# A change to a kernel

A Trainium2 kernel in raw Bass for eight cores. Each change is traced through the code before it is run; then its result is given, and at the end why.

## The inputs

From the reference program:

~~~python
D_MODEL = 1024
BATCH = 1
SEQ = 512
DEPTH = 2
CHUNK = 64
EPS = 1e-6
N_A_LAYERS = DEPTH // 2
N_B_LAYERS = DEPTH - N_A_LAYERS
SSM_EXPAND = 2
D_INNER = SSM_EXPAND * D_MODEL
SSM_HEAD_DIM = 64
N_SSM_HEADS = D_INNER // SSM_HEAD_DIM
N_SSM_GROUPS = 8
HEADS_PER_GROUP = N_SSM_HEADS // N_SSM_GROUPS
D_STATE = 128
SSM_CONV = 4
D_CONV_CH = D_INNER + 2 * N_SSM_GROUPS * D_STATE
D_IN_PROJ = D_INNER + D_CONV_CH + N_SSM_HEADS
ATT_HEAD_DIM = 64
N_Q_HEADS = D_MODEL // ATT_HEAD_DIM
N_KV_HEADS = 4
Q_PER_KV = N_Q_HEADS // N_KV_HEADS
Q_DIM = N_Q_HEADS * ATT_HEAD_DIM
KV_DIM = N_KV_HEADS * ATT_HEAD_DIM
WINDOW = 128
WINDOW_CHUNKS = WINDOW // CHUNK
D_FF = 2816
FFN_CONV = 3
kernel_name = "yoco_mamba2_swa_sink_convffn"
~~~

The reference program's inputs, by name, type and shape, before any split over the cores:

~~~text
x: float32 [1, 512, 1024]
a_norm_pre: float32 [1, 1024]
a_in_proj: float32 [1, 1024, 6176]
a_conv_w: float32 [1, 4, 4096]
a_conv_b: float32 [1, 4096]
a_dt_bias: float32 [1, 32]
a_a_log: float32 [1, 32]
a_d_skip: float32 [1, 32]
a_gate_norm: float32 [1, 2048]
a_out_proj: float32 [1, 2048, 1024]
a_norm_post: float32 [1, 1024]
kv_norm: float32 [1024]
w_kv: float32 [1024, 512]
b_kv: float32 [512]
b_norm_pre: float32 [1, 1024]
w_q: float32 [1, 1024, 1024]
b_q: float32 [1, 1024]
sinks: float32 [1, 16]
w_o: float32 [1, 1024, 1024]
b_o: float32 [1, 1024]
b_norm_post: float32 [1, 1024]
f_norm_pre: float32 [2, 1024]
f_up: float32 [2, 1024, 5632]
f_conv_w: float32 [2, 3, 5632]
f_conv_b: float32 [2, 5632]
f_down: float32 [2, 2816, 1024]
f_norm_post: float32 [2, 1024]
~~~

## The kernel

This version passes the check below. Parts that the changes do not touch are left out, as marked.

~~~python
from contextlib import ExitStack
import numpy as np
import concourse.bass as bass
from concourse import mybir
from concourse.alu_op_type import AluOpType as ALU
F32, F32R = mybir.dt.float32, mybir.dt.float32r
ACT = mybir.ActivationFunctionType
AX_X = mybir.AxisListType.X
EXP_SET = "natural_log_exp_and_others"
P = 128
CORES = 8
DM, SEQ, EPS = 1024, 512, 1e-6
KT = DM // P
# ... lines 14 to 17 left out
FT = DFF // P
CH = 64
# ... lines 20 to 23 left out
OUT = CH
NQ = OUT + 2
PAD = P - NQ
NV = 3 * CH
NU = NV + 2
HALO = 4
NC_ = NU + HALO
W0, WC0, V0, Q0T = SEQ - NU, SEQ - NC_, SEQ - NV, SEQ - NQ
L2 = 3 * SC - W0
CS0 = 2 * SC - 1
NCS, CW = SEQ - CS0, W0 - CS0
OUT_K = DI // P
GROUP_SLABS = 6
N_IN = NG * GROUP_SLABS
OUT0 = N_IN
# ... lines 39 to 57 stand in the diff
    if _n == MORE0:
        _order = [RING + i for i in range(MORE)] + _order
    _place = _order.pop(0)
    _held = [m for m in range(_n) if PLACES[m][0] == _place]
    PLACES.append((_place, _held[-1] if _held else None, len(_held) + 1))
    _order.append(_place)
_cols, _n = {}, 0
for _name, _count in (("a_pre", KT), ("a_conv", 4 * 32), ("a_convb", 32), ("a_gate", OUT_K), ("a_post", KT),
                      ("kvn", KT), ("b_kv", 4), ("b_pre", KT), ("b_q", KT), ("b_o", KT), ("b_post", KT),
                      ("f_pre", 2 * KT), ("f_conv", 2 * 3 * 2 * FT), ("f_convb", 2 * 2 * FT), ("f_post", 2 * KT)):
# ... lines 68 to 76 left out
class Steps:
# ... lines 78 to 84 left out
    def link(self, ins):
        self.done(ins)
        self.wait()
# ... lines 88 to 90 left out
def col(k, name, i):
    return k.par[:, COL[name] + i:COL[name] + i + 1]
def sp_program(k, sp):
    def slab(n):
        place, before, _ = PLACES[n]
        if before is not None and split_order(before) is not None:
            sp.wait_ge(*k.lo_ready(before))
        elif before is not None:
            sp.wait_ge(k.slab_used, before + 1)
        elif n == MORE0:
            sp.wait_ge(k.slab_used, N_IN)
        sp.dma_start(k.raw[place], k.d_slabs[n * P:(n + 1) * P, :]).then_inc(k.raw_loaded[place], 16)
# ... lines 103 to 108 left out
    slab(0)
    x_tiles(1, 2)
    slab(1)
    x_tiles(3, 4)
    slab(2)
# ... lines 114 to 120 left out
    for n in range(3, U0):
        slab(n)
# ... lines 123 to 125 left out
    sp.dma_start(k.rows[:, :], k.d_rows.to_broadcast([OUT, DM])).then_inc(k.late_loaded, 16)
    for n in range(U0, N_SLABS):
        slab(n)
# ... lines 129 to 133 left out
def pool_program(k, pool):
    pool.memset(k.ones[:, :], 1.0).then_inc(k.ones_set, 1)
    pool.wait_ge(k.ones_set, 1)
    pool.affine_select(out=k.ident[:, :], in_=k.ones[:, :], compare_op=ALU.is_equal, fill=0.0,
# ... lines 138 to 147 left out
    pool.wait_ge(k.slab_used, U0)
    pool.memset(k.o2[:, :, NQ:P], 0.0).then_inc(k.padded, 1)
    pool.memset(k.hs1[:, :, NQ:P], 0.0).then_inc(k.padded, 1)
    add_squares(0, NU)
    add_squares(1, NV)
# ... lines 153 to 156 left out
def pe_program(k, pe):
    ps = k.ps
# ... lines 159 to 161 left out
    def full(n, c, bank):
        wh, wl = parts(n, c)
        pe.matmul(ps[:, bank, :], wh, k.hs[:, c, 0, :], start=(c == 0), stop=False)
        pe.matmul(ps[:, bank, :], wh, k.hs[:, c, 1, :], start=False, stop=False)
        return pe.matmul(ps[:, bank, :], wl, k.hs[:, c, 0, :], start=False, stop=(c == KT - 1))
    def window(n, c, bank):
# ... lines 168 to 170 left out
        return pe.matmul(ps[:, bank, 0:src.shape[1]], weights(n, c), src, start=(c == 0), stop=(c == KT - 1))
    def slab_ready(n):
        if split_order(n) is not None:
            pe.wait_ge(*k.lo_ready(n))
        else:
            place, _, held = PLACES[n]
            pe.wait_ge(k.raw_loaded[place], 16 * held)
    def weights(n, c, w=P):
        return k.raw[PLACES[n][0]][:, c * w:(c + 1) * w]
    def slab(n, bank, block):
        slab_ready(n)
        for c in range(KT):
            last = block(n, c, bank)
        last.then_inc(k.slab_used, 1)
    def first_slabs(jobs, parts_done, base, also=None, skew=0, lead=0):
        for step in range(KT + lead + skew * (len(jobs) - 1)):
            if step < KT:
                pe.wait_ge(parts_done, base + step + 1)
            if also:
                also(step)
            for j, (n, bank, block) in enumerate(jobs):
                c = step - lead - skew * j
                if not 0 <= c < KT:
                    continue
                if c == 0:
                    slab_ready(n)
                last = block(n, c, bank)
                if c == KT - 1:
                    last.then_inc(k.slab_used, 1)
    pe.wait_ge(k.ones_set, 1)
    pe.wait_ge(k.consts_ready, 2)
    def keep_clock(n, bank=7, at=0):
        for _ in range(n):
            last = pe.matmul(ps[:, bank, at:at + P], k.ones[:, :], k.ones[:, :], start=True, stop=True)
        return last
    def ssd_1(g):
# ... lines 207 to 213 left out
        for j in range(2):
            for c in range(4):
                t = slice(c * SC, (c + 1) * SC)
                last = pe.transpose(ps[:, 5 + j, t], k.xt[p][:, j, t], k.ident[:, :])
            last.then_inc(k.xtok_ready, 1)
        pe.wait_ge(k.xbc_done, g * 4 + 3)
        for c in range(3):
            t = slice(c * SC, (c + 1) * SC)
            last = pe.transpose(ps[:, 7, t], k.bt[p][:, t], k.ident[:, :])
# ... lines 223 to 244 left out
    def ssd_4(g):
        pe.wait_ge(k.state_done, g + 1)
        for j, bank in enumerate((7, 4)):
            for c, t in enumerate((slice(0, L2), slice(L2, NU))):
                last = pe.matmul(ps[:, bank, t], k.hst[:, c, j * P:(j + 1) * P], k.ct[g % 2][:, t], start=True, stop=True)
# ... lines 250 to 253 left out
    def token_columns():
        pe.wait_ge(k.dtw_done, 1)
        for c in range(4):
            for i, src in enumerate((k.dt_, k.cs, k.dtw)):
                last = pe.transpose(ps[:, 4, c * 96 + i * NH:c * 96 + (i + 1) * NH], src[:, c * SC:(c + 1) * SC], k.ident[0:NH, 0:NH])
        last.then_inc(k.tok_ready, 1)
    def in_proj_group(G):
        g = G - 1
        for j in range(GROUP_SLABS if G < NG else 2):
            n = G * GROUP_SLABS - 2 + j
            if n < GROUP_SLABS:
                slab(n, FIRST_BANKS[n], window)
# ... lines 266 to 274 left out
            slab(n, j % 3, window if j in (0, 1, 5) else full)
# ... lines 276 to 287 left out
    def with_first_slabs(step):
        if step < KT:
            w = slice(step * NH, (step + 1) * NH)
            if step == 0:
                pe.wait_ge(k.wdt_lo_done, 1)
            pe.matmul(ps[0:NH, 3, :], k.wdt_hi[:, w], k.hs[:, step, 0, :], start=(step == 0), stop=False)
            pe.matmul(ps[0:NH, 3, :], k.wdt_hi[:, w], k.hs[:, step, 1, :], start=False, stop=False)
            last = pe.matmul(ps[0:NH, 3, :], k.wdt_lo[:, w], k.hs[:, step, 0, :], start=False, stop=(step == KT - 1))
        if step == KT - 1:
            last.then_inc(k.dt_ready, 1)
        if step == SUM_STEP:
            pe.wait_ge(k.sq_added, KT)
            pe.matmul(ps[:, 6, :], k.ones[:, :], k.acc[:, :], start=True, stop=True).then_inc(k.sums_ready, 1)
    keep_clock(WARM[0])
    first_slabs([(j, FIRST_BANKS[j], full) for j in range(3)], k.lo_part_done, 0, with_first_slabs, 2, 1)
    slab(3, FIRST_BANKS[3], window)
    for G in range(1, NG + 1):
        in_proj_group(G)
    def out_part(kk, *ms):
        for m in ms:
            last = pe.matmul(ps[:, m, 0:NU], weights(OUT0 + kk, m), k.yn[:, kk, :], start=(kk == 0), stop=False)
        return last
    def slab_rows(n, src, width, start=False, order=range(KT), free={}):
        slab_ready(n)
        for m in order:
            if m in free:
                pe.wait_ge(k.u_done, free[m])
            last = pe.matmul(ps[:, m, 0:width], weights(n, m), src, start=start, stop=False)
        last.then_inc(k.slab_used, 1)
    def tail_rows(n, srcs, width):
        for j in range(2):
            slab_ready(n + j)
        for m in range(KT):
            for j in range(2):
                last = pe.matmul(ps[:, m, 0:width], weights(n + j, m), srcs[j], start=False, stop=(j == 1))
                if m == KT - 1 and j == 0:
                    last.then_inc(k.slab_used, 1)
            last.then_inc(k.mix_ready if m < KT - 1 else k.slab_used, 1)
    pe.wait_ge(k.xbc_scaled, 4 * NG)
    for kk in range(EARLY):
        slab_ready(OUT0 + kk)
        pe.wait_ge(k.yn_done, kk + 1)
        out_part(kk, 2)
    keep_clock(WARM[3], 4)
# ... lines 332 to 346 left out
    for kk in range(EARLY):
        out_part(kk, 3).then_inc(k.slab_used, 1)
# ... lines 349 to 358 left out
    def pre_squares(t, width):
        pe.wait_ge(k.bsq_added, t * (KT - 1) + KT - 1)
        pe.matmul(ps[:, 7, 0:width], k.ones[:, :], k.stream_sums[:, 0:width], start=True, stop=True).then_inc(k.sq_summed, 1)
    post_squares(0, NU)
    keep_clock(WARM[1], 7, 256).then_inc(k.warmed, 1)
    up = lambda n, c, bank: pe.matmul(ps[:, bank, 0:NU], weights(n, c), k.hs0[:, c, :], start=(c == 0), stop=(c == KT - 1))
    first_slabs([(U0 + j, j, up) for j in range(4)], k.part_done, 0, lambda step: step == KT and pre_squares(0, NU), 1)
    for p in range(2, FT):
        if p >= 3:
            pe.wait_ge(k.u_done, p - 2)
        for v in range(2):
            slab(U0 + 2 * p + v, 2 * (p % 3) + v, up)
    last_up = [2 * (p % 3) + v for p in range(FT - 3, FT) for v in range(2)]
    for kk in range(FT - 2):
        pe.wait_ge(k.f_prod_done, kk + 1)
        if kk == 0:
            slab_rows(D0, k.f0[:, 0, :], NV, True, (6, 7, *last_up), {last_up[2 * i]: FT - 2 + i for i in range(3)})
        else:
            slab_rows(D0 + kk, k.f0[:, kk, :], NV)
    pe.wait_ge(k.f_prod_done, FT)
    tail_rows(D0 + FT - 2, [k.f0[:, FT - 2 + j, :] for j in range(2)], NV)
# ... lines 380 to 428 stand in the diff
        for t in range(4):
            c = slice(t * NQ, (t + 1) * NQ)
            pe.transpose(ps[:, a, c], k.probs[u][:, t, 0:P], k.ident[0:NQ, 0:NQ])
            last = pe.transpose(ps[0:CH, b, c], k.probs[u][:, t, P:NV], k.ident[0:NQ, 0:NQ])
        last.then_inc(k.pt_ready, 1)
    def mix_values(u):
        kt, h = u // 2, u % 2
        pe.wait_ge(k.pta_done, u + 1)
        pe.wait_ge(k.ptb_done[kt], h + 1)
# ... lines 438 to 453 stand in the diff
                                 start=(j == 0), stop=(j == 3))
                if m == KT - 1:
# ... lines 456 to 472 stand in the diff
            last = pe.matmul(ps[:, bank, 0:NQ], k.ones[:, :], k.sqs[:, c, 0:NQ], start=(c == 0), stop=(c == KT - 1))
        if half:
            last.then_inc(k.sq1_summed, 1)
    sum_squares(k.osq_done, 0, 7)
    keep_clock(WARM[2], 2)
    sum_squares(k.osq_done, 1, 7)
    keep_clock(WARM[2], 2)
    for ct in range(CT1):
        if ct >= 3:
            pe.wait_ge(k.u1_done, ct - 2)
        for i in range(4):
            n = U1 + 4 * ct + i
            slab_ready(n)
            for c in range(KT):
                if n == U1 and c % 4 == 0:
                    pe.wait_ge(k.hs1_done, c // 4 + 1)
                last = pe.matmul(ps[:, ct % 3, i * P:(i + 1) * P], weights(n, c), k.hs1[:, c, :], start=(c == 0), stop=(c == KT - 1))
            last.then_inc(k.slab_used, 1)
# ... lines 491 to 493 left out
    def down_pair(p, ct):
        for e in range(2):
            last = pe.matmul(ps[OUT * e:OUT * e + OUT, 4 + ct, :], k.f1[:, 2 * p + e, :], weights(D1 + 2 * p + e, ct, 512),
                             start=(p == 0), stop=(p == FT // 2 - 1))
            if ct:
                last.then_inc(k.slab_used, 1)
        return last
    def pair_ready(p):
        pe.wait_ge(k.f1_prod_done, p + 1)
        slab_ready(D1 + 2 * p)
        slab_ready(D1 + 2 * p + 1)
    for p in range((FT - LATE) // 2):
        if p == 2:
            for c in range(KT):
                last = pe.transpose(ps[0:OUT, 6 + c // 4, (c % 4) * P:(c % 4 + 1) * P], k.h1[:, c, 2:NQ], k.ident[:, :])
# ... lines 509 to 519 left out
def act_program(k, act):
    ps = k.ps
    own = Steps(act, k.act_own)
    def high(G, j):
        n, i = G * GROUP_SLABS + j, 3 * G + j
        if i >= HALVES:
            act.wait_ge(k.slab_used, (i - HALVES) // 3 * GROUP_SLABS + (i - HALVES) % 3 + 1)
        place, _, held = PLACES[n]
        act.wait_ge(k.raw_loaded[place], 16 * held)
        act.activation(k.whi[i % HALVES][:, :], k.raw[place], ACT.Copy).then_inc(k.hi_act, 1)
    def rsqrt(out, src, scale=1.0 / DM):
        n = src.shape[0]
        own.link(act.activation(out, src, ACT.Ln, bias=k.eps[0:n, :], scale=scale))
        return act.activation(out, out, ACT.Exp, scale=-0.5)
# ... lines 534 to 536 left out
    for c in range(KT):
        act.wait_ge(k.x_loaded[c], 16)
        act.activation(k.hs[:, c, 0, :], k.h[:, c, :], ACT.Copy, scale=col(k, "a_pre", c)).then_inc(k.hi_part_done, 1)
        if c == 0:
            act.wait_ge(k.wdt_loaded, 16)
            act.activation(k.wdt_hi[:, :], k.wdt[:, :], ACT.Copy).then_inc(k.wdt_hi_done, 1)
# ... lines 543 to 551 left out
    rsqrt(k.rpre[:, :], ps[:, 6, :]).then_inc(k.rstd_done, 1)
    def softplus_steps():
# ... lines 554 to 556 left out
        own.link(act.activation(k.dtx[:, :], k.dta[:, :], ACT.Identity, bias=k.hpar[:, 0:1]))
        own.link(act.activation(k.dta[:, :], k.dtx[:, :], ACT.Abs))
        act.activation(k.dte[:, :], k.dta[:, :], ACT.Exp, scale=-1.0).then_inc(k.dt_exp, 1)
# ... lines 560 to 562 left out
        own.link(act.activation(k.dtl[:, :], k.dtu[:, :], ACT.Ln))
        act.activation(k.dtr[:, :], k.dtl[:, :], ACT.Exp, scale=-1.0).then_inc(k.dt_exp, 1)
    def decay_sums():
        act.wait_ge(k.cs_done, 4)
        act.dma_start(k.d_cs, k.cs[:, :]).then_inc(k.cs_stored, 16)
        for c in range(4):
            t = slice(c * SC, (c + 1) * SC)
            act.activation(k.dtw[:, t], k.cs[:, t], ACT.Exp, scale=-1.0, bias=k.cs[:, (c + 1) * SC - 1:(c + 1) * SC]).then_inc(k.dt_exp, 1)
    def load_cs(g):
        if g >= 2:
            act.wait_ge(k.ydiag_ready, g - 1)
        rows = k.d_cs[g * HG:(g + 1) * HG, CS0:SEQ].rearrange("(o h) t -> o h t", o=1)
        act.dma_start(k.csb[g % 2][:, :, :], rows.to_broadcast([P, HG, NCS])).then_inc(k.cs_loaded[g % 2], 16)
    def tap0(G, i):
# ... lines 577 to 581 left out
        act.activation(dst, src, ACT.Identity, bias=col(k, "a_convb", tile), scale=col(k, "a_conv", 3 * 32 + tile)).then_inc(k.tap0_done, 1)
# ... lines 583 to 598 left out
    def decays(g):
# ... lines 600 to 602 left out
        for hh in range(HG):
            h = g * HG + hh
            for c, t in ((2, slice(CW, CW + L2)), (3, slice(CW + L2, NCS))):
                own.done(act.activation(k.csb[g % 2][:, hh, t], k.csb[g % 2][:, hh, t], ACT.Relu,
                                        bias=k.tok[:, c * 96 + NH + h:c * 96 + NH + h + 1], scale=-1.0))
        for j in range(2):
            act.wait_ge(k.act_own, own.n - (0 if j else HG))
            m = k.csb[g % 2][:, 2 * j:2 * j + 2, CW:NCS]
            act.activation(m, m, ACT.Exp, scale=-1.0).then_inc(k.l_done, 1)
    def b_tokens(g):
# ... lines 613 to 615 left out
        act.activation(k.btok[:, :, :], ps[:, 7, 0:3 * SC].rearrange("p (c n) -> p c n", c=3), ACT.Copy).then_inc(k.btok_done, 1)
    def gate_copy(g):
# ... lines 618 to 620 left out
        act.activation(k.grstd[:, :], ps[:, 3, 0:NU], ACT.Copy).then_inc(k.gate_copied, 1)
    def gate_rstd(g):
        act.wait_ge(k.gate_copied, g + 1)
        rsqrt(k.grstd[:, :], k.grstd[:, :], scale=1.0 / (DI // NG)).then_inc(k.gate_rstd_done, 1)
# ... lines 625 to 687 left out
    def mix_squares(t, end, width):
        for m in range(KT):
            if m < KT - 1:
                act.wait_ge(k.mix_ready, (KT - 1) * t + m + 1)
            else:
                act.wait_ge(k.slab_used, end)
            act.activation(k.sqs[:, m, 0:width], ps[:, m, 0:width], ACT.Square).then_inc(k.bsq_done, 1)
        act.wait_ge(k.sq_summed, 2 * t + 1)
        rsqrt(k.rpost[:, 0:width], ps[:, 0, 256:256 + width]).then_inc(k.rstd_done, 1)
    def next_parts(t, name, off, dst, h0, width):
# ... lines 698 to 703 stand in the diff
    mix_squares(0, U0, NU)
    next_parts(0, "f_pre", 0, k.hs0, W0, NU)
    for p in range(FT):
        q = p % 2
        act.wait_ge(k.u_done, p + 1)
        if p >= 2:
            act.wait_ge(k.f_prod_done, p - 1)
        for v in range(2):
            tile = p + v * FT
            act.activation(k.cv[q][:, v, :], k.u[q][:, v, 2:NU], ACT.Identity, bias=col(k, "f_convb", tile),
                           scale=col(k, "f_conv", 2 * 2 * FT + tile)).then_inc(k.ftap0_done, 1)
        act.wait_ge(k.fconv_done, 2 * p + 1)
        act.activation(k.cv[q][:, 0, :], k.cv[q][:, 0, :], ACT.Silu).then_inc(k.fsilu_done, 1)
# ... lines 717 to 731 stand in the diff
            act.activation(k.probs[u][:, i, :], k.probs[u][:, i, :], ACT.Exp, bias=k.nmax[u][:, i:i + 1],
                           scale=CH ** -0.5, accum_out=k.psum_[u][:, i:i + 1])
        act.activation(k.esink[u][:, :], k.dsink[u][:, :], ACT.Exp).then_inc(k.exp_done, 1)
    def probs_by_keys(u):
        act.wait_ge(k.pt_ready, u + 1)
        if u < 2:
            act.activation(k.ptb[u][:, :, :].rearrange("p i q -> p (i q)"), ps[0:CH, VALUE_BANKS[u][1], 0:4 * NQ], ACT.Copy).then_inc(k.ptb_done[0], 1)
        if u >= 2:
            act.wait_ge(k.o_ready, u - 1)
# ... lines 741 to 749 stand in the diff
    exp_scores(2)
    exp_scores(3)
    probs_by_keys(2)
    probs_by_keys(3)
    o_copy(1)
    for half in range(2):
        act.wait_ge(k.mixt_done, half + 1)
        act.activation(k.sqs[:, 4 * half:4 * half + 4, 0:NQ], k.mixt[:, 4 * half:4 * half + 4, :], ACT.Square).then_inc(k.osq_done, 1)
    act.wait_ge(k.sq1_summed, 1)
# ... lines 759 to 764 left out
    for ct in range(CT1):
# ... lines 766 to 769 left out
        for i in range(4):
            tile = 2 * ct + i % 2 + (i // 2) * FT
            last = act.activation(k.cv1[q][:, i, :], k.u1[q][:, i, 2:NQ], ACT.Identity,
                                  bias=col(k, "f_convb", 2 * FT + tile), scale=col(k, "f_conv", (3 + 2) * 2 * FT + tile))
# ... lines 774 to 777 left out
    def low_half(half):
        if half == 0:
            act.wait_ge(k.down_ready, 1)
        else:
            act.wait_ge(k.slab_used, N_SLABS)
        act.activation(k.lowd[:, half, :], ps[OUT:2 * OUT, 4 + half, :], ACT.Copy).then_inc(k.lowd_done, 1)
# ... lines 784 to 792 left out
def dve_program(k, dve):
    ps = k.ps
    own = Steps(dve, k.dve_own)
    dve.memset(k.eps[:, :], EPS).then_inc(k.eps_set, 1)
    dve.wait_ge(k.scales_loaded, 16)
    for c in range(KT):
        dve.wait_ge(k.hi_part_done, c + 1)
        dve.scalar_tensor_tensor(out=k.hs[:, c, 1, :], in0=k.h[:, c, :], scalar=col(k, "a_pre", c), in1=k.hs[:, c, 0, :],
                                 op0=ALU.mult, op1=ALU.subtract).then_inc(k.lo_part_done, 1)
# ... lines 802 to 813 left out
    for c in range(KT):
        dve.wait_ge(k.x_loaded[c], 16)
        dve.tensor_scalar(k.hw[:, c, :], k.h[:, c, WC0:SEQ], col(k, "a_pre", c), None, ALU.mult).then_inc(k.window_done, 1)
    dve.wait_ge(k.par_loaded, 16)
    dve.wait_ge(k.rstd_done, 1)
    def scale_xbc(G, i):
        dve.wait_ge(k.slab_used, G * GROUP_SLABS + i + 1)
# ... lines 821 to 823 left out
        bank = (2, 0, 1, 2)[i] if G else FIRST_BANKS[i]
        if i == 3:
            if G:
                dve.wait_ge(k.z_scaled, G * 2)
            dve.tensor_tensor(k.xbc[1][:, 0:NC_], ps[:, bank, 0:NC_], k.rpre[:, WC0:SEQ], ALU.mult).then_inc(k.xbc_scaled, 1)
        else:
            dve.tensor_tensor(k.xbc[i % 2][:, :], ps[:, bank, :], k.rpre[:, :], ALU.mult).then_inc(k.xbc_scaled, 1)
    def conv(G, i):
# ... lines 832 to 835 left out
        for s in (1, 2, 3):
            src, dst = (u[:, HALO - s:NC_ - s], acc[:, 0:NU]) if i == 3 else (u[:, 0:SEQ - s], acc[:, s:SEQ])
            ins = dve.scalar_tensor_tensor(out=dst, in0=src, scalar=col(k, "a_conv", (3 - s) * 32 + tile), in1=dst,
                                           op0=ALU.mult, op1=ALU.add)
            if s < 3:
                own.link(ins)
            else:
                ins.then_inc(k.conv_done, 1)
    def scale_z(g, j):
        dve.wait_ge(k.slab_used, g * GROUP_SLABS + GROUP_SLABS - 1 + j)
        if g:
            dve.wait_ge(k.y_done, g * 2)
        bank = j if g else FIRST_BANKS[4 + j]
        dve.tensor_tensor(k.sz[:, j, :], ps[:, bank, 0:NU], k.rpre[:, W0:SEQ], ALU.mult).then_inc(k.z_scaled, 1)
# ... lines 850 to 852 left out
    def dt_steps():
        dve.wait_ge(k.dt_ready, 1)
        dve.tensor_tensor(k.dta[:, :], ps[0:NH, 3, :], k.rpre[0:NH, :], ALU.mult).then_inc(k.dt_scaled, 1)
# ... lines 856 to 861 left out
        own.link(dve.tensor_scalar(k.dta[:, :], k.dtu[:, :], -1.0, None, ALU.add))
        own.link(dve.tensor_tensor(k.dte[:, :], k.dte[:, :], k.dta[:, :], ALU.subtract))
    def decay_steps():
        dve.wait_ge(k.dt_exp, 3)
        own.link(dve.tensor_tensor(k.dte[:, :], k.dte[:, :], k.dtr[:, :], ALU.mult))
        own.link(dve.tensor_tensor(k.dte[:, :], k.dte[:, :], k.dtl[:, :], ALU.add))
        own.link(dve.scalar_tensor_tensor(out=k.dt_[:, :], in0=k.dtx[:, :], scalar=0.0, in1=k.dte[:, :], op0=ALU.max, op1=ALU.add))
        own.link(dve.tensor_tensor(k.dt_[:, :], k.dt_[:, :], k.dtmask[:, :], ALU.mult))
        own.link(dve.tensor_scalar(k.dta[:, :], k.dt_[:, :], k.aneg[:, :], -1.0, ALU.mult, ALU.mult))
        for c in range(4):
            t = slice(c * SC, (c + 1) * SC)
            dve.tensor_tensor_scan(out=k.cs[:, t], data0=k.ones[0:NH, :], data1=k.dta[:, t], initial=0.0,
                                   op0=ALU.mult, op1=ALU.add).then_inc(k.cs_done, 1)
    def dt_columns():
        dve.wait_ge(k.dt_exp, 7)
        dve.wait_ge(k.cs_done, 4)
        dve.tensor_tensor(k.dtw[:, :], k.dtw[:, :], k.dt_[:, :], ALU.mult).then_inc(k.dtw_done, 1)
# ... lines 879 to 883 left out
    def ssd_1(g):
# ... lines 885 to 887 left out
        dve.tensor_tensor(k.cbm[:, 0:L2], ps[:, 3, 0:L2], k.tri[:, SC - L2:SC], ALU.mult)
        dve.tensor_tensor(k.cbm[:, L2:NU], ps[:, 3, L2:NU], k.tri[:, :], ALU.mult).then_inc(k.cbm_done, 1)
    def x_tokens(g):
        if g:
            dve.wait_ge(k.ydiag_ready, g)
        for j in range(2):
            dve.wait_ge(k.xtok_ready, g * 2 + j + 1)
            for dst, i, c0, n in ((k.xdt, 0, 2, 2), (k.xdd, 2, 0, 3)):
                h0 = g * HG + 2 * j
                w = tokv[:, c0:c0 + n, i, h0:h0 + 2].rearrange("p c (h o) -> p c h o", o=1)
                dve.tensor_tensor(dst[:, :, j * P:(j + 1) * P].rearrange("p c (h d) -> p c h d", h=2),
                                  ps[:, 5 + j, c0 * SC:(c0 + n) * SC].rearrange("p (c h d) -> p c h d", c=n, h=2),
                                  w.to_broadcast([P, n, 2, 64]), ALU.mult).then_inc(k.xtok_done, 1)
    def ssd_2(g):
        dve.wait_ge(k.cbm_done, g + 1)
        for j in range(2):
            dve.wait_ge(k.l_done, g * 2 + j + 1)
            m = k.csb[g % 2][:, 2 * j:2 * j + 2, CW:NCS]
            dve.tensor_tensor(m, m, mid(k.cbm[:, :], 2), ALU.mult).then_inc(k.m_done, 1)
    def ssd_3(g):
# ... lines 908 to 911 left out
        for c in (1, 2):
            w = k.dec[g % 2][:, :, c - 1:c].to_broadcast([P, HG, 64])
            before = ps[:, 4, 0:256] if c == 1 else k.hst[:, 0, :]
            own.link(dve.tensor_tensor(k.htmp[:, :].rearrange("p (h d) -> p h d", h=HG),
                                       before.rearrange("p (h d) -> p h d", h=HG), w, ALU.mult))
            added = ps[:, 4, 256:512] if c == 1 else ps[:, 3, 0:256]
            ins = dve.tensor_tensor(k.hst[:, c - 1, :], k.htmp[:, :], added, ALU.add)
            if c == 1:
                own.link(ins)
            else:
                ins.then_inc(k.state_done, 1)
    def ssd_4(g):
        dve.wait_ge(k.ydiag_ready, g + 1)
        for j in range(2):
            tile = g * 2 + j
            own.link(dve.scalar_tensor_tensor(out=k.yt[j][:, :], in0=k.xt[g % 2][:, j, W0:SEQ], scalar=k.dskip[:, tile:tile + 1],
                                              in1=ps[:, 5 + j, 0:NU], op0=ALU.mult, op1=ALU.add))
            if j == 0:
                dve.wait_ge(k.yoff_ready, g + 1)
            own.link(dve.tensor_tensor(k.yo, ps[:, (7, 4)[j], 0:NU], k.e2[g % 2][:, j, :], ALU.mult))
            own.link(dve.tensor_tensor(k.yt[j][:, :], k.yt[j][:, :], k.yo, ALU.add))
            if j == 0:
                dve.wait_ge(k.z_done, g * 2 + 2)
            dve.tensor_tensor(k.yg[:, tile % 4, :], k.yt[j][:, :], k.sz[:, j, :], ALU.mult).then_inc(k.y_done, 1)
# ... lines 936 to 938 left out
    def norm_y(g):
        dve.wait_ge(k.gate_rstd_done, g + 1)
        for tile in (2 * g, 2 * g + 1):
            dve.scalar_tensor_tensor(out=k.yn[:, tile, :], in0=k.yg[:, tile % 4, :], scalar=col(k, "a_gate", tile),
                                     in1=k.grstd[:, :], op0=ALU.mult, op1=ALU.mult).then_inc(k.yn_done, 1)
# ... lines 944 to 996 left out
    def boundary(t, w_post, off, h0, width):
        dve.wait_ge(k.rstd_done, 2 + 2 * t)
        def scaled(c):
            if c == KT - 1:
                dve.wait_ge(k.warmed, t + 1)
            own.done(dve.scalar_tensor_tensor(out=k.mix[:, c, 0:width], in0=ps[:, c, 0:width], scalar=col(k, w_post, off + c),
                                              in1=k.rpost[:, 0:width], op0=ALU.mult, op1=ALU.mult))
        scaled(0)
        for c in range(KT):
            own.wait()
            dve.tensor_tensor(k.h[:, c, h0:SEQ], k.h[:, c, h0:SEQ], k.mix[:, c, 0:width], ALU.add).then_inc(k.h_done, 1)
# ... lines 1008 to 1011 left out
    def f_product(p):
# ... lines 1013 to 1015 left out
        dve.tensor_tensor(k.f0[:, p, :], k.cv[q][:, 0, :], k.cv[q][:, 1, :], ALU.mult).then_inc(k.f_prod_done, 1)
    for p in range(FT):
        q, b = p % 2, 2 * (p % 3)
        dve.wait_ge(k.slab_used, U0 + 2 * p + 2)
        dve.tensor_tensor(k.u[q][:, :, :], ps[:, b:b + 2, 0:NU], mid(k.rpre[:, 0:NU], 2), ALU.mult).then_inc(k.u_done, 1)
# ... lines 1021 to 1023 left out
        for s in (1, 2):
            for v in range(2):
# ... lines 1026 to 1029 left out
                w = col(k, "f_conv", (2 - s) * 2 * FT + p + v * FT)
                ins = dve.scalar_tensor_tensor(out=k.cv[q][:, v, :], in0=k.u[q][:, v, 2 - s:NU - s], scalar=w, in1=k.cv[q][:, v, :],
                                               op0=ALU.mult, op1=ALU.add)
                if s == 1:
                    own.done(ins)
                else:
                    ins.then_inc(k.fconv_done, 1)
    f_product(FT - 1)
    dve.wait_ge(k.late_loaded, 16 * 4)
    own.link(dve.tensor_scalar(k.nsink[:, :], k.nsink[:, :], -1.0, None, ALU.mult))
# ... lines 1040 to 1055 stand in the diff
            r = slice(64 * h, 64 * h + 64)
            dve.tensor_tensor(k.qz[r, 4 * kt:4 * kt + 4, h, :], k.qs[r, :, :], b[r, :, :].to_broadcast([64, 4, NQ]), ALU.add).then_inc(k.qz_done, 1)
    def masked_max(u):
        dve.wait_ge(k.scores_ready, u + 1)
        kt, h = u // 2, u % 2
        for i, bank in enumerate(SCORE_BANKS[u]):
            own.done(dve.tensor_tensor(k.probs[u][:, 2 * i:2 * i + 2, :], ps[0:NQ, bank, 0:2 * NV].rearrange("p (i t) -> p i t", i=2),
                                       mid(k.amask[:, :], 2), ALU.add))
        own.wait()
        dve.tensor_reduce(out=k.rmax[u][:, :], in_=k.probs[u][:, :, :], axis=AX_X, op=ALU.max).then_inc(k.masked, 1)
        dve.wait_ge(k.masked, u + 1)
        sink = k.nsink[:, kt * 8 + h * 4:kt * 8 + h * 4 + 4]
        own.link(dve.scalar_tensor_tensor(out=k.nmax[u][:, :], in0=k.rmax[u][:, :], scalar=-(CH ** -0.5), in1=sink, op0=ALU.mult, op1=ALU.min))
        dve.tensor_tensor(k.dsink[u][:, :], k.nmax[u][:, :], sink, ALU.subtract).then_inc(k.nmax_done, 1)
    def normalise(u):
        dve.wait_ge(k.exp_done, u + 1)
        own.link(dve.tensor_tensor(k.den[u][:, :], k.psum_[u][:, :], k.esink[u][:, :], ALU.add))
        own.link(dve.reciprocal(k.den[u][:, :], k.den[u][:, :]))
        w = k.den[u][:, :].rearrange("p (i o) -> p i o", o=1).to_broadcast([NQ, 4, NV])
        dve.tensor_tensor(k.probs[u][:, :, :], k.probs[u][:, :, :], w, ALU.mult).then_inc(k.probs_done, 1)
    def probs_by_keys(u):
        dve.wait_ge(k.pt_ready, u + 1)
        dve.wait_ge(k.o_ready, u - 1)
        dve.tensor_copy(k.ptb[u % 2][:, :, :].rearrange("p i q -> p (i q)"), ps[0:CH, VALUE_BANKS[u % 2][1], 0:4 * NQ]).then_inc(k.ptb_done[1], 1)
    def by_tile(name, off, half):
# ... lines 1081 to 1092 stand in the diff
    normalise(3)
    probs_by_keys(2)
    probs_by_keys(3)
    halves = [slice(0, 4), slice(4, 8)]
    def o_half(kt, half):
        return ps[:, HALF_BANKS[kt][half], :].rearrange("p (i q) -> p i q", i=4)[:, :, 0:NQ]
    dve.wait_ge(k.slab_used, O0 + 4)
    for half, t in enumerate(halves):
        own.done(dve.tensor_tensor(k.mixa[:, t, :], o_half(0, half), by_tile("b_o", 0, half), ALU.add))
    own.wait()
    for half, t in enumerate(halves):
        if half == 0:
            dve.wait_ge(k.half_ready, 1)
        else:
            dve.wait_ge(k.slab_used, U1)
        dve.tensor_tensor(k.mixt[:, t, :], o_half(1, half), k.mixa[:, t, :], ALU.add).then_inc(k.mixt_done, 1)
    for half, t in enumerate(halves):
        dve.wait_ge(k.mixt_done, half + 1)
        own.done(dve.tensor_tensor(k.mixw[:, t, :], k.mixt[:, t, :], by_tile("b_post", 0, half), ALU.mult))
    dve.wait_ge(k.rcol_done, 1)
    own.wait()
    def weigh(t):
        own.done(dve.tensor_tensor(k.mixw[:, t, :], k.mixw[:, t, :], mid(k.rpost1[:, :], 4), ALU.mult))
    weigh(halves[0])
    for half, t in enumerate(halves):
        own.wait()
        dve.tensor_tensor(k.h1[:, t, :], k.mixw[:, t, :], k.h[:, t, Q0T:SEQ], ALU.add).then_inc(k.h1_done, 1)
# ... lines 1120 to 1122 left out
        dve.tensor_tensor(k.hs1[:, t, 0:NQ], k.h1[:, t, :], by_tile("f_pre", KT, half), ALU.mult).then_inc(k.hs1_done, 1)
    dve.wait_ge(k.rcol_done, 2)
    own.link(dve.tensor_tensor(k.rpre1[:, :], k.rpre1[:, :], k.colmask[:, :], ALU.mult))
    def f1_product(ct):
# ... lines 1127 to 1129 left out
        dve.tensor_tensor(k.f1[:, 2 * ct:2 * ct + 2, :], k.cv1[q][:, 0:2, :], k.cv1[q][:, 2:4, :], ALU.mult).then_inc(k.f1_prod_done, 1)
    for ct in range(CT1):
        q = ct % 2
        dve.wait_ge(k.slab_used, U1 + 4 * ct + 4)
        dve.tensor_tensor(k.u1[q][:, :, :], ps[:, ct % 3, :].rearrange("p (i q) -> p i q", i=4)[:, :, 0:NQ],
                          mid(k.rpre1[:, :], 4), ALU.mult).then_inc(k.u1_done, 1)
# ... lines 1136 to 1139 left out
        for s in (1, 2):
            if s == 2:
                own.wait()
            for i in range(4):
                tile = 2 * ct + i % 2 + (i // 2) * FT
                ins = dve.scalar_tensor_tensor(out=k.cv1[q][:, i, :], in0=k.u1[q][:, i, 2 - s:NQ - s],
                                               scalar=col(k, "f_conv", (3 + 2 - s) * 2 * FT + tile), in1=k.cv1[q][:, i, :],
                                               op0=ALU.mult, op1=ALU.add)
# ... lines 1148 to 1151 left out
    for half in range(2):
# ... lines 1153 to 1155 left out
        own.done(dve.tensor_tensor(k.outw[:, half, :], k.down[:, half, :], k.rows[:, half * 512:(half + 1) * 512], ALU.mult))
# ... lines 1157 to 1161 left out
    for half in range(2):
        dve.scalar_tensor_tensor(out=k.down[:, half, :], in0=k.outw[:, half, :], scalar=k.rcol[:, 0:1], in1=ps[0:OUT, 6 + half, :],
                                 op0=ALU.mult, op1=ALU.add).then_inc(k.final_done, 1)
def trunk(nc, d_x, d_slabs, d_wdt, d_par, d_hpar, d_dskip, d_sinks, d_rows, d_dtmask, d_amask, d_colmask, d_out):
# ... lines 1166 to 1169 left out
    k.d_cs = nc.dram_tensor("cs_scratch", (NH, SEQ), F32, kind="Internal").ap()
    with ExitStack() as ctx:
# ... lines 1172 to 1175 left out
        k.h = sb(ctx, "h", [P, KT, SEQ])
        k.raw = [sb(ctx, f"raw{s}", [P, DM])[:, :] for s in range(RING)]
        k.par = sb(ctx, "par", [P, N_COLS])
        k.ones, k.ident, k.tri = (sb(ctx, x, [P, P]) for x in ("ones", "ident", "tri"))
        k.eps = sb(ctx, "eps", [P, 1])
        k.rpre = sb(ctx, "rpre", [P, SEQ])
        k.sq = two(ctx, "sq", [P, SEQ])
        k.stream_sums = k.sq[0]
        with ExitStack() as st:
            with ExitStack() as s2:
                k.whi = [sb(s2, f"whi{s}", [P, DM], F32R) for s in range(HALVES)]
                k.wlo = [sb(s2, f"wlo{s}", [P, DM], F32R) for s in range(HALVES)]
                k.hs = sb(s2, "hs", [P, KT, 2, SEQ], F32R)
                k.xt, k.bt, k.ct = two(s2, "xt", [P, 2, SEQ]), two(s2, "bt", [P, SEQ]), two(s2, "ct", [P, NU])
                k.cacc, k.xbc = two(s2, "cacc", [P, SEQ]), two(s2, "xbc", [P, SEQ])
# ... lines 1191 to 1204 left out
                with ExitStack() as s3:
                    k.wdt = sb(s3, "wdt", [P, KT * NH])
                    k.wdt_hi, k.wdt_lo = (sb(s3, x, [P, KT * NH], F32R) for x in ("wdt_hi", "wdt_lo"))
                    k.acc = sb(s3, "acc", [P, SEQ])
                    k.dtx, k.dta, k.dte, k.dtu, k.dt_, k.dtr, k.cs, k.dtmask = (
                        sb(s3, x, [NH, SEQ]) for x in ("dtx", "dta", "dte", "dtu", "dt_", "dtr", "cs", "dtmask"))
# ... lines 1211 to 1213 left out
            k.rows = sb(st, "rows", [OUT, DM])
            k.nsink, k.amask, k.colmask = sb(st, "nsink", [NQ, 16]), sb(st, "amask", [NQ, NV]), sb(st, "colmask", [P, NQ])
            k.rpost = sb(st, "rpost", [P, NU])
            k.raw += [sb(st, f"more{i}", [P, DM])[:, :] for i in range(MORE)]
            k.sqs, k.mix = sb(st, "sqs", [P, KT, NU]), sb(st, "mix", [P, KT, NU])
            k.qz = sb(st, "qz", [P, KT, 2, NQ])
            k.o2, k.hs1 = sb(st, "o2", [P, KT, P]), sb(st, "hs1", [P, KT, P])
            k.mixa, k.mixt, k.mixw = (sb(st, x, [P, KT, NQ]) for x in ("mixa", "mixt", "mixw"))
            with ExitStack() as s2:
                k.hs0 = sb(s2, "hs0", [P, KT, NU])
                k.f0 = sb(s2, "f0", [P, FT, NV])
                k.u, k.cv = two(s2, "u", [P, 2, NU]), two(s2, "cv", [P, 2, NV])
            with ExitStack() as s2:
                k.hk, k.hq = sb(s2, "hk", [P, KT, NV]), sb(s2, "hq", [P, KT, P])
                k.kvs = two(s2, "kvs", [P, NV])
                k.kp, k.vp = sb(s2, "kp", [P, 2, NV]), sb(s2, "vp", [P, 2, NV])
                k.vtok = sb(s2, "vtok", [P, 4, P])
                k.qs = sb(s2, "qs", [P, 4, NQ])
                k.probs = [sb(s2, f"probs{u}", [NQ, 4, NV]) for u in range(4)]
                k.rmax, k.nmax, k.dsink, k.esink, k.psum_, k.den = (
                    [sb(s2, f"{x}{u}", [NQ, 4]) for u in range(4)] for x in ("rmax", "nmax", "dsink", "esink", "psum", "den"))
                k.pta, k.ptb = two(s2, "pta", [P, 4, NQ]), two(s2, "ptb", [CH, 4, NQ])
# ... lines 1236 to 1243 left out
        k.ps = ctx.enter_context(nc.psum_tensor("ps", [P, 8, 512], F32))
        def sems(*names):
            return [ctx.enter_context(nc.semaphore(name)) for name in names]
        k.wdt_loaded, k.par_loaded, k.small_loaded, k.late_loaded, k.stored, k.ones_set, k.consts_ready, k.eps_set = sems(
            "wdt_loaded", "par_loaded", "small_loaded", "late_loaded", "stored", "ones_set", "consts_ready", "eps_set")
        k.hi_act, k.scales_loaded, k.lo_dve, k.window_done, k.slab_used, k.act_own, k.dve_own = sems(
            "hi_act", "scales_loaded", "lo_dve", "window_done", "slab_used", "act_own", "dve_own")
# ... lines 1251 to 1266 left out
        k.mix_ready, k.bsq_done, k.bsq_added, k.sq_summed, k.h_done, k.part_done, k.warmed, k.padded = sems(
            "mix_ready", "bsq_done", "bsq_added", "sq_summed", "h_done", "part_done", "warmed", "padded")
        k.u_done, k.ftap0_done, k.fconv_done, k.fsilu_done, k.f_prod_done = sems(
            "u_done", "ftap0_done", "fconv_done", "fsilu_done", "f_prod_done")
        k.hq_done, k.kv_scaled, k.kv_done, k.vtok_ready, k.vtok_done, k.qz_zeroed, k.qz_done = sems(
            "hq_done", "kv_scaled", "kv_done", "vtok_ready", "vtok_done", "qz_zeroed", "qz_done")
        k.scores_ready, k.masked, k.nmax_done, k.exp_done, k.probs_done, k.pt_ready, k.pta_done = sems(
            "scores_ready", "masked", "nmax_done", "exp_done", "probs_done", "pt_ready", "pta_done")
        k.o_ready, k.o_done, k.half_ready, k.mixt_done, k.osq_done, k.sq1_summed, k.rcol_done = sems(
            "o_ready", "o_done", "half_ready", "mixt_done", "osq_done", "sq1_summed", "rcol_done")
# ... lines 1277 to 1300 left out
def kernel(**inputs):
# ... lines 1302 to 1304 left out
    def tiles(v):
        return v.reshape(-1, P).T
    def slabs_a(w):
        return w.reshape(KT, P, -1, P).transpose(2, 1, 0, 3).reshape(-1, P, DM)
    w_in = a["a_in_proj"][0]
    w_in_tiles = slabs_a(w_in[:, :N_IN * P])
    xbc = DI // P
    order = [t for g in range(NG) for t in (xbc + 2 * g, xbc + 2 * g + 1, xbc + 16 + g, xbc + 24 + g, 2 * g, 2 * g + 1)]
    def by_kv(v, axis):
        v = np.moveaxis(v, axis, 0)
# ... lines 1315 to 1324 stand in the diff
        "a_pre": a["a_norm_pre"], "a_conv": a["a_conv_w"], "a_convb": a["a_conv_b"], "a_gate": a["a_gate_norm"],
        "a_post": a["a_norm_post"], "kvn": a["kv_norm"], "b_kv": a["b_kv"], "b_pre": a["b_norm_pre"],
        "b_q": by_kv(a["b_q"][0], 0), "b_o": a["b_o"], "b_post": a["b_norm_post"], "f_pre": a["f_norm_pre"],
        "f_conv": a["f_conv_w"], "f_convb": a["f_conv_b"], "f_post": a["f_norm_post"],
    }
    arrays = {
        "slabs": slabs.reshape(N_SLABS * P, DM),
        "wdt": w_in[:, N_IN * P:].reshape(KT, P, NH).transpose(1, 0, 2).reshape(P, KT * NH),
        "par": np.concatenate([tiles(params[n]) for n in COL], axis=1),
        "hpar": np.stack([a["a_dt_bias"][0], a["a_a_log"][0]], axis=1),
        "dskip": a["a_d_skip"][0].reshape(OUT_K, 2).T,
        "sinks": a["sinks"][0].reshape(1, 16),
        "rows": a["f_norm_post"][1].reshape(1, DM),
    }
    arrays = {n: np.ascontiguousarray(v) for n, v in arrays.items()}
    padded = np.concatenate([np.zeros((SEQ - OUT, DM), np.float32), a["x"][0]])
    maps, shapes = [], {}
    for core in range(CORES):
        first = (core + 1) * OUT - SEQ
        within = np.arange(SEQ) + first >= 0
        key_chunk, key = np.arange(NV) // CH, within[V0:]
        query_chunk = np.where(np.arange(NQ) < 2, 1, 2)
        seen = (key_chunk <= query_chunk[:, None]) & (key_chunk >= query_chunk[:, None] - 1) & key
        own = {
            "x": padded[core * OUT:core * OUT + SEQ].T.reshape(KT, P, SEQ).transpose(1, 0, 2),
            "dtmask": np.broadcast_to(within.astype(np.float32), (NH, SEQ)),
# ... lines 1351 to 1353 left out
        own = {n: np.ascontiguousarray(v) for n, v in own.items()} | arrays
# ... lines 1355 to 1358 left out
    out = nc.dram_tensor("out", (OUT, DM), F32, kind="ExternalOutput").ap()
    trunk(nc, *(args[n] for n in ("x", "slabs", "wdt", "par", "hpar", "dskip", "sinks", "rows", "dtmask", "amask", "colmask")), out)
    r = run_bass_kernel_spmd(nc, maps, core_ids=list(range(CORES)))
    return np.concatenate([np.asarray(x["out"]) for x in r.results])[None]
~~~

## The check

Each version is built for the chip and then run in the instruction-level simulator with its race detector on. The run must end, and the outputs must be finite and agree with the reference within bounds. A version can fail by a data race, a semaphore race, a deadlock, NaN or inf, wrong values, a read of memory that it has not written, or a refusal by the build. The simulator fills memory that was never written with NaN and refuses most reads of bytes that still belong to an earlier tile.

## Change 1, to the kernel above

~~~diff
--- before.py
+++ after.py
@@ -39,19 +39,22 @@
 U0 = OUT0 + OUT_K
 D0 = U0 + 2 * FT
 KV0 = D0 + FT
-QS0 = KV0 + 4
-O0 = QS0 + KT
+QS0 = KV0 + 2
+VS0 = QS0 + KT
+O0 = VS0 + 2
 U1 = O0 + KT
 D1 = U1 + 2 * FT
 N_SLABS = D1 + FT
 CT1 = 2 * DFF // 512
 SUM_STEP = 10
 FIRST_BANKS = (2, 0, 1, 7, 4, 5)
-WARM = (9, 10, 4, 8, 6)
+WARM = (9, 10, 4, 8, 2)
 LATE = 4
-SCORE_BANKS = ((7, 0), (1, 2), (4, 5), (7, 0))
-HALF_BANKS = ((5, 0), (4, 6))
-VALUE_BANKS = ((6, 1), (3, 2))
+Q_ORDER = (0, 4, 1, 2, 3, 5, 6, 7)
+SCORE_BANKS = ((7, 0), (1, 4), (7, 0), (1, 4))
+HALF_BANKS = ((7, 4), (5, 6))
+VALUE_BANKS = ((5, 6), (2, 3))
+MIX_BANKS = (0, 1)
 MORE0 = OUT0 + RING
 PLACES, _order = [], list(range(RING))
 for _n in range(N_SLABS):
@@ -380,49 +383,43 @@
     post_squares(1, NV)
     keep_clock(WARM[1], 7, 256).then_inc(k.warmed, 1)
     kv = lambda n, c, bank: pe.matmul(ps[:, bank, 0:NV], weights(n, c), k.hk[:, c, :], start=(c == 0), stop=(c == KT - 1))
-    first_slabs([(KV0 + j, j, kv) for j in range(4)], k.part_done, KT, lambda step: step == KT and pre_squares(1, NV), 1)
-    def query_slab(t):
-        slab_ready(QS0 + t)
-        for c in range(KT):
-            if t == 0:
-                pe.wait_ge(k.hq_done, c + 1)
-            last = pe.matmul(ps[:, 5 + t // 4, (t % 4) * P:(t % 4 + 1) * P], weights(QS0 + t, c), k.hq[:, c, :],
-                             start=(c == 0), stop=(c == KT - 1))
-        last.then_inc(k.slab_used, 1)
+    def query(n, c, bank):
+        t = Q_ORDER[n - QS0]
+        if n < QS0 + 2:
+            pe.wait_ge(k.hq_done, c + 1)
+        return pe.matmul(ps[:, 2 + t // 4, (t % 4) * P:(t % 4 + 1) * P], weights(n, c), k.hq[:, c, :],
+                         start=(c == 0), stop=(c == KT - 1))
+    first_slabs([(KV0, 0, kv), (KV0 + 1, 1, kv), (QS0, 2, query), (QS0 + 1, 3, query)], k.part_done, KT,
+                lambda step: step == KT and pre_squares(1, NV), 1)
     def scores(u):
         kt, h = u // 2, u % 2
         pe.wait_ge(k.qz_done, u + 1)
         pe.wait_ge(k.kv_done, kt + 1)
         if u == 1:
-            pe.wait_ge(k.kv_scaled, 3)
-        if u == 2:
+            pe.wait_ge(k.kv_scaled, 2)
+        if u >= 2:
+            pe.wait_ge(k.masked, u - 1)
+        if u == 3:
             pe.wait_ge(k.vtok_done, 1)
-        if u == 3:
-            pe.wait_ge(k.masked, 1)
         for t in range(4):
             last = pe.matmul(ps[0:NQ, SCORE_BANKS[u][t // 2], (t % 2) * NV:(t % 2 + 1) * NV], k.qz[:, kt * 4 + t, h, :], k.kp[:, kt, :],
                              start=True, stop=True)
         last.then_inc(k.scores_ready, 1)
-    for t in range(KT):
-        query_slab(t)
-        if t == 2:
-            pe.wait_ge(k.kv_done, 4)
-            for kt in range(2):
-                pe.transpose(ps[:, 4, kt * P:(kt + 1) * P], k.vp[:, kt, 0:P], k.ident[:, :])
-                last = pe.transpose(ps[0:CH, 4, (2 + kt) * P:(3 + kt) * P], k.vp[:, kt, P:NV], k.ident[:, :])
-            last.then_inc(k.vtok_ready, 1)
-        if t == 5:
-            scores(0)
-            scores(1)
-    scores(2)
-    scores(3)
+    def v_tokens():
+        pe.wait_ge(k.masked, 2)
+        pe.wait_ge(k.kv_done, 4)
+        for kt in range(2):
+            pe.transpose(ps[:, 4, kt * P:(kt + 1) * P], k.vp[:, kt, 0:P], k.ident[:, :])
+            last = pe.transpose(ps[0:CH, 4, (2 + kt) * P:(3 + kt) * P], k.vp[:, kt, P:NV], k.ident[:, :])
+        last.then_inc(k.vtok_ready, 1)
     def values(u):
         kt, h = u // 2, u % 2
         a, b = VALUE_BANKS[u % 2]
         pe.wait_ge(k.probs_done, u + 1)
         if u == 0:
+            pe.wait_ge(k.kv_scaled, 4)
+        if u == 1:
             pe.wait_ge(k.qz_done, 4)
-            pe.wait_ge(k.masked, 2)
         if u >= 2:
             pe.wait_ge(k.pta_done, u - 1)
             pe.wait_ge(k.ptb_done[0], u - 1)
@@ -438,16 +435,17 @@
         if h == 0:
             pe.wait_ge(k.masked, 3 + kt)
         r = slice(64 * h, 64 * h + 64)
-        pe.matmul(ps[r, (4, 7)[kt], 0:4 * NQ], k.vtok[:, kt, r], k.pta[u % 2][:, :, :], start=True, stop=False)
-        pe.matmul(ps[r, (4, 7)[kt], 0:4 * NQ], k.vtok[0:CH, 2 + kt, r], k.ptb[u % 2][:, :, :], start=False, stop=True).then_inc(k.o_ready, 1)
-    def o_columns(kt):
+        pe.matmul(ps[r, MIX_BANKS[kt], 0:4 * NQ], k.vtok[:, kt, r], k.pta[u % 2][:, :, :], start=True, stop=False)
+        pe.matmul(ps[r, MIX_BANKS[kt], 0:4 * NQ], k.vtok[0:CH, 2 + kt, r], k.ptb[u % 2][:, :, :], start=False, stop=True).then_inc(k.o_ready, 1)
+    def o_ready(kt):
         pe.wait_ge(k.o_done, kt + 1)
         if kt == 0:
             pe.wait_ge(k.masked, 4)
             pe.wait_ge(k.padded, 2)
         for j in range(4):
             slab_ready(O0 + 4 * kt + j)
-        for m in range(KT):
+    def o_columns(kt, *ms):
+        for m in ms:
             for j in range(4):
                 kk = 4 * kt + j
                 last = pe.matmul(ps[:, HALF_BANKS[kt][m // 4], (m % 4) * P:(m % 4 + 1) * P], weights(O0 + kk, m), k.o2[:, kk, :],
@@ -456,17 +454,32 @@
                     last.then_inc(k.slab_used, 1)
             if kt and m == 3:
                 last.then_inc(k.half_ready, 1)
+    for i in range(2, 6):
+        slab(QS0 + i, 2, query)
+    scores(0)
+    scores(1)
+    for i in range(6, KT):
+        slab(QS0 + i, 3, query)
+    for i in range(2):
+        slab(VS0 + i, 5 + i, kv)
+    scores(2)
+    v_tokens()
     values(0)
     values(1)
+    scores(3)
     mix_values(0)
     mix_values(1)
-    keep_clock(WARM[4], 6)
-    o_columns(0)
+    keep_clock(WARM[4], 4)
+    o_ready(0)
+    o_columns(0, 0, 1, 2, 3, 4, 5)
     values(2)
     values(3)
+    o_columns(0, 6)
     mix_values(2)
     mix_values(3)
-    o_columns(1)
+    o_columns(0, 7)
+    o_ready(1)
+    o_columns(1, *range(KT))
     def sum_squares(done, half, bank):
         pe.wait_ge(done, half + 1)
         for c in range(4 * half, 4 * half + 4):
@@ -698,6 +711,8 @@
         for c in range(KT):
             act.wait_ge(k.h_done, KT * t + c + 1)
             act.activation(dst[:, c, :], k.h[:, c, h0:SEQ], ACT.Copy, scale=col(k, name, off + c)).then_inc(k.part_done, 1)
+            if t:
+                act.activation(k.hq[:, c, :], k.h[:, c, SEQ - P:SEQ], ACT.Copy, scale=col(k, "b_pre", c)).then_inc(k.hq_done, 1)
             act.activation(k.sqs[:, c, 0:width], k.h[:, c, h0:SEQ], ACT.Square).then_inc(k.bsq_done, 1)
         act.wait_ge(k.sq_summed, 2 * t + 2)
         rsqrt(k.rpre[:, 0:width], ps[:, 7, 0:width]).then_inc(k.rstd_done, 1)
@@ -717,15 +732,14 @@
     act.preload_act_table_set(EXP_SET)
     mix_squares(1, KV0, NV)
     next_parts(1, "kvn", 0, k.hk, V0, NV)
-    for c in range(KT):
-        act.activation(k.hq[:, c, :], k.h[:, c, SEQ - P:SEQ], ACT.Copy, scale=col(k, "b_pre", c)).then_inc(k.hq_done, 1)
-    for i in range(4):
+    def kv_bias(i):
         act.wait_ge(k.kv_scaled, i + 1)
         dst = (k.kp if i < 2 else k.vp)[:, i % 2, :]
         act.activation(dst, k.kvs[i % 2][:, :], ACT.Identity, bias=col(k, "b_kv", i)).then_inc(k.kv_done, 1)
-    act.wait_ge(k.vtok_ready, 1)
-    act.activation(k.vtok[:, 0:2, :], ps[:, 4, 0:2 * P].rearrange("p (k d) -> p k d", k=2), ACT.Copy)
-    act.activation(k.vtok[0:CH, 2:4, :], ps[0:CH, 4, 2 * P:4 * P].rearrange("p (k d) -> p k d", k=2), ACT.Copy).then_inc(k.vtok_done, 1)
+    def v_tokens():
+        act.wait_ge(k.vtok_ready, 1)
+        act.activation(k.vtok[:, 0:2, :], ps[:, 4, 0:2 * P].rearrange("p (k d) -> p k d", k=2), ACT.Copy)
+        act.activation(k.vtok[0:CH, 2:4, :], ps[0:CH, 4, 2 * P:4 * P].rearrange("p (k d) -> p k d", k=2), ACT.Copy).then_inc(k.vtok_done, 1)
     def exp_scores(u):
         act.wait_ge(k.nmax_done, u + 1)
         for i in range(4):
@@ -741,9 +755,14 @@
         act.activation(k.pta[u % 2][:, :, :].rearrange("p i q -> p (i q)"), ps[:, VALUE_BANKS[u % 2][0], 0:4 * NQ], ACT.Copy).then_inc(k.pta_done, 1)
     def o_copy(kt):
         act.wait_ge(k.o_ready, 2 * kt + 2)
-        act.activation(k.o2[:, kt * 4:kt * 4 + 4, 0:NQ], ps[:, (4, 7)[kt], 0:4 * NQ].rearrange("p (i q) -> p i q", i=4), ACT.Copy).then_inc(k.o_done, 1)
+        act.activation(k.o2[:, kt * 4:kt * 4 + 4, 0:NQ], ps[:, MIX_BANKS[kt], 0:4 * NQ].rearrange("p (i q) -> p i q", i=4), ACT.Copy).then_inc(k.o_done, 1)
+    kv_bias(0)
+    kv_bias(1)
     exp_scores(0)
     exp_scores(1)
+    kv_bias(2)
+    kv_bias(3)
+    v_tokens()
     probs_by_keys(0)
     probs_by_keys(1)
     o_copy(0)
@@ -1040,16 +1059,18 @@
     dve.memset(k.qz[:, :, :, :], 0.0).then_inc(k.qz_zeroed, 1)
     boundary(1, "f_post", 0, V0, NV)
     dve.wait_ge(k.rstd_done, 5)
-    for i in range(4):
-        dve.wait_ge(k.slab_used, KV0 + i + 1)
-        if i >= 2:
+    def kv_scale(i):
+        if i < 2:
+            dve.wait_ge(k.slab_used, KV0 + i + 1)
+        else:
+            dve.wait_ge(k.slab_used, VS0 + i - 1)
             dve.wait_ge(k.kv_done, i - 1)
-        dve.tensor_tensor(k.kvs[i % 2][:, :], ps[:, i, 0:NV], k.rpre[:, 0:NV], ALU.mult).then_inc(k.kv_scaled, 1)
+        dve.tensor_tensor(k.kvs[i % 2][:, :], ps[:, (0, 1, 5, 6)[i], 0:NV], k.rpre[:, 0:NV], ALU.mult).then_inc(k.kv_scaled, 1)
     def queries(kt):
-        dve.wait_ge(k.slab_used, QS0 + 4 * kt + 4)
+        dve.wait_ge(k.slab_used, QS0 + (5, KT)[kt])
         if kt:
             dve.wait_ge(k.qz_done, 2)
-        own.link(dve.tensor_tensor(k.qs[:, :, :], ps[:, 5 + kt, :].rearrange("p (i q) -> p i q", i=4)[:, :, PAD:P],
+        own.link(dve.tensor_tensor(k.qs[:, :, :], ps[:, 2 + kt, :].rearrange("p (i q) -> p i q", i=4)[:, :, PAD:P],
                                    mid(k.rpre[:, NV - NQ:NV], 4), ALU.mult))
         b = k.par[:, COL["b_q"] + 4 * kt:COL["b_q"] + 4 * kt + 4].rearrange("p (i o) -> p i o", o=1)
         for h in range(2):
@@ -1081,12 +1102,16 @@
         i = COL[name] + off + 4 * half
         return k.par[:, i:i + 4].rearrange("p (i o) -> p i o", o=1).to_broadcast([P, 4, NQ])
     dve.wait_ge(k.qz_zeroed, 1)
+    kv_scale(0)
+    kv_scale(1)
     queries(0)
     masked_max(0)
     masked_max(1)
     queries(1)
     normalise(0)
+    kv_scale(2)
     normalise(1)
+    kv_scale(3)
     masked_max(2)
     masked_max(3)
     normalise(2)
@@ -1315,10 +1340,11 @@
         v = v.reshape(2, 2, 4, CH, *v.shape[1:]).swapaxes(1, 2).reshape(v.shape)
         return np.moveaxis(v, 0, axis)
     up1 = a["f_up"][1].reshape(DM, 2, CT1, 2 * P).transpose(0, 2, 1, 3).reshape(DM, -1)
+    kv_slabs = slabs_a(a["w_kv"])
     slabs = np.concatenate([
         w_in_tiles[order], a["a_out_proj"][0].reshape(-1, P, DM),
         slabs_a(a["f_up"][0]).reshape(2, FT, P, DM).swapaxes(0, 1).reshape(-1, P, DM), a["f_down"][0].reshape(-1, P, DM),
-        slabs_a(a["w_kv"]), slabs_a(by_kv(a["w_q"][0], 1)), by_kv(a["w_o"][0], 0).reshape(-1, P, DM),
+        kv_slabs[:2], slabs_a(by_kv(a["w_q"][0], 1))[list(Q_ORDER)], kv_slabs[2:], by_kv(a["w_o"][0], 0).reshape(-1, P, DM),
         slabs_a(up1), a["f_down"][1].reshape(-1, P, DM),
     ])
     params = {
~~~

### Trace

1. The hunks, in order.
 - Constants: slab order becomes K (2), Q (8, permuted by `Q_ORDER`), V (2). `WARM[4]` goes 6→2. New `SCORE_BANKS`, `HALF_BANKS`, `VALUE_BANKS`, `MIX_BANKS`.
 - PE: `query` joins `first_slabs`; the waits in `scores` and `values` change; V transposes move to `v_tokens`; `mix_values` goes to banks 0/1; `o_columns` is split by m; new order, with `keep_clock(WARM[4], 4)`.
 - ACT: `hq` is written inside `next_parts`; `kv_bias` and `v_tokens` are deferred.
 - DVE: `kv_scale(i)` on banks 0, 1, 5, 6; `queries` on banks 2/3; new order.
 - Host: slabs concatenated in the new order.

2. Slab numbering. QS0 = KV0+2, VS0 = KV0+10, O0 = KV0+12, the same O0 as before. Host order is `kv_slabs[:2]`, Q by (0,4,1,2,3,5,6,7), then `kv_slabs[2:]`. `query` uses `Q_ORDER[n - QS0]` for the column position, so tile t lands at bank 2+t//4, columns (t%4)*128. The b_q column stays natural. Host and device agree.

3. Does PE consume slabs in counter order? `first_slabs` increments for KV0, KV0+1, QS0, QS0+1 at steps 7, 8, 9, 10. Then QS0+2..5, QS0+6..7, VS0, VS0+1 follow. `o_columns` increments at m=7: four by `o_columns(0, 7)`, four by `o_columns(1, ...)`. The order matches the numbers, so SP's `before + 1` waits stay sound.

4. `hq` early: it shares space with hs0 and f0. ACT has passed `act.wait_ge(k.slab_used, end)` with end = KV0 in `mix_squares`, so every f0 matmul is complete. Its source, `k.h[:, c, SEQ - P:SEQ]`, lies inside the V0..SEQ range and follows `h_done`. PE waits `hq_done` c+1 for QS0 and QS0+1; the later slabs run behind value 8. Closed.

5. Query groups. Interleaved groups t=0 (bank 2) and t=4 (bank 3) use different banks, so one `start` does not clear the other's bits. Later groups in each bank are sequential. `queries(0)` waits for QS0+5, which covers t=0,4,1,2,3; PE is then in bank 3 for t=5 while DVE reads bank 2. `queries(1)` waits QS0+8. Bank 3 is finished.

6. `kv_scale`: i=0,1 wait KV0+1, KV0+2; i=2,3 wait VS0+1, VS0+2. Banks (0,1,5,6) match the PE writes. `kvs[i%2]` reuse waits `kv_done` 1 and 2. Correct.

7. Scores by bank.
 - u=0 (7,0): `qz_done` 1 follows DVE's `rstd_done` 5, so ACT's bank 7 read is over; `kv_done` 1 covers bank 0.
 - u=1 (1,4): `kv_scaled` 2 covers bank 1; bank 4's mix data was consumed in `boundary`, before `kv_scale`.
 - u=2 (7,0): `masked` 1 covers both.
 - `v_tokens` in bank 4: `masked` 2.
 - u=3 (1,4): `masked` 2 and `vtok_done` 1.
 All are ordered.

8. Could the engines wait in a ring? PE `v_tokens` needs `kv_done` 4, from ACT `kv_bias(3)`, after `exp_scores(1)`, from `masked_max(1)`, from `scores(1)`. DVE reaches `kv_scale(3)` after `normalise(1)`, which needs only `exp_done` 2. `queries(1)` needs PE slab QS0+7, issued before `scores(2)`. `masked_max(3)` needs `scores(3)`, behind `values(0)` and `values(1)`, which need `probs_done` 1 and 2, both earlier on DVE. No cycle.

9. `values(0)` in (5,6): `kv_scaled` 4 covers the V reads. `values(1)` in (2,3): `qz_done` 4 covers both query reads. `mix_values(0)` in bank 0: `pe.wait_ge(k.masked, 3 + kt)` gives 3, and `masked_max(2)` has read bank 0. `mix_values(1)` adds only `pta_done` 2 and `ptb_done[0]` 2.

10. Next comes `keep_clock(WARM[4], 4)`, that is, two matmuls with `start=True` into `ps[:, 4, 0:128]`. Who still owns bank 4? `scores(3)` has `SCORE_BANKS[3] = (1, 4)`, so t=2,3 put scores at bank 4, partitions 0:66, columns 0:384. Their reader is DVE `masked_max(3)`, i=1: `ps[0:NQ, bank, 0:2 * NV]`, which signals through `masked` 4. Has PE waited for 4 here?
 - Last `masked` wait on PE: 3, in `mix_values(0)`.
 - `pta_done` 2 and `ptb_done[0]` 2 come from ACT `probs_by_keys(0/1)`, which ACT issues after `v_tokens` and before `exp_scores(2)`; nothing there depends on `masked_max(3)`.
 - `pe.wait_ge(k.masked, 4)` sits in `o_ready(0)`, one line after `keep_clock`.
 - `keep_clock` has no wait of its own.
 So the write of ones·ones (128.0) over columns 0:128 is not ordered with the DVE read of the same bytes. The Trainium skill's PSUM page also makes a TensorE write beside a VectorE read of one bank and quadrant a collision.

11. Does DVE order help? DVE signals `masked` 3 inside `masked_max(2)`, then still does that unit's sink steps before `masked_max(3)` reads bank 4. `masked` 3 therefore precedes the read rather than following it. The race stands.

12. Remaining places, briefly. `o_columns(0)` in (7,4) follows `masked` 4. `values(2)`/`values(3)` wait `pta_done` and `ptb_done[0]` u-1. `mix_values(2)` in bank 1 waits `masked` 4. `o_columns(1)` in (5,6) follows `pta_done` 3 and `ptb_done[1]` 1 from `mix_values(2)`. `o_copy` reads `MIX_BANKS`, matching the writes. The local `o_ready` does not clash with `k.o_ready`.

13. Weighing: numbering, space reuse, bank handovers and progress all close, apart from the warm-up matmuls in bank 4. They can destroy part of the last unit's scores, but the missing order itself is present on every schedule, and the race detector would meet it first. The forecast is a data race between PE `keep_clock(WARM[4], 4)` and DVE `masked_max(3)`.

Verdict before the run: it fails with a data race (chance of passing: 4 in 100).

### Result

The version failed with a data race.

~~~text
PsumBankConflict: PSUM bank conflict (core 0): DVE READ(ps) and the earlier PE WRITE(ps) both use PSUM bank 4, partitions 0-31, and nothing orders them: the earlier instruction is PE instruction #1886 and engine DVE is only synchronized with PE instructions through #1880.
Prior Instruction I-2852 :  PE Matmult out=[dt.float32@ps_set+2048:[[4096, 128], [1, 128]]] in=[dt.float32@ones_set:[[128, 128], [1, 128]], dt.float32@ones_set:[[128, 128], [1, 128]]] start_tensor_calc=True stop_tensor_calc=True tile_size=(128, 128) tile_position=(0, 0) 
Current Instruction I-5840 : DVE TensorTensor out=[dt.float32@probs3_set+384:[[768, 66], [1, 384]]] in=[dt.float32@ps_set+2048:[[4096, 66], [1, 384]], dt.float32@amask_set:[[192, 66], [0, 2], [1, 192]]] op=AluOpType.add  update:S[dve_own]++1
~~~

## Trying a fix

Step 10 found this: PE #1886 is a `keep_clock(WARM[4], 4)` matmul and the DVE read is `masked_max(3)` at i=1, writing `probs3`. The dummies need a bank already released while `masked` 4 is pending; bank 6 is, and moving them behind `o_ready(0)` would defeat their purpose.

~~~diff
--- before.py
+++ after.py
@@ -470,5 +470,5 @@
     mix_values(0)
     mix_values(1)
-    keep_clock(WARM[4], 4)
+    keep_clock(WARM[4], 6)
     o_ready(0)
     o_columns(0, 0, 1, 2, 3, 4, 5)
~~~

Bank 6 is released: `values(0)` waited `kv_scaled` 4 for the V read, and `mix_values(0)` waited `ptb_done[0]` 1 for the ACT copy. Its next writer is `values(2)` on PE itself, whose transposes overwrite all the columns read later. No count or space changes. The remaining risk is a second fault behind the first, in the split `o_columns` or the early `hq`; the printed waits cover both. Chance of passing: 92 in 100.

The patched version passed the check.

The run confirms that the check accepts the warm-up in bank 6; the patched version was not run on a chip. The patch cures the fault: the dummy matmuls leave the bank whose scores are still being read, and no wait is added. It gives up no overlap, and the change's slab order and other banks stay. The printed code shows no other place to mend.

## Why change 1 failed

The rule is that PE may write a PSUM bank only after a wait that covers another engine's last read or write of that bank in the quadrants that PE writes, even when the product is never used. The warm-up matmuls write all four quadrants. It is in the Trainium skill's PSUM page, which asks for semaphore guards by bank and quadrant.

Before the change the warm-up went to bank 6, whose `values(0)` data was covered by `pta_done` 1, and `scores(3)` used banks 7 and 0. A chip would be exposed too (not run): a late DVE read takes 128.0 in place of scores, and a simultaneous one is a bank collision.

The trace in hindsight. The forecast was right, and steps 10 and 11 decided it; both hold. The failing result alone did not settle all the places closed in steps 2 to 9 and 12. The patched version, which differs from the failing one only in the bank of `keep_clock`, passed, so the check found no fault in them.

To carry over. When a change reassigns PSUM banks, treat warm-up matmuls as real writes: find another engine's last read or write of their new bank, in the quadrants that they write, and the wait on PE that covers it before the call, not the one just after.
